# A change to a kernel

A Trainium2 kernel in raw Bass. Each change is traced through the code before it is run; then its result is given, and at the end why.

## The inputs

From the reference program:

~~~python
D_MODEL = 2048
BATCH = 1
SEQ = 256
DEPTH = 1
DEC_BATCH = 1
DEC_SEQ = 1024
PAST_LEN = 512
GRID_W = 64
NA_HEADS = 16
HEAD_DIM = 64
NA_WIDTH = NA_HEADS * HEAD_DIM
POOL_WINDOWS = (2, 4, 8, 16)
N_POOL = len(POOL_WINDOWS)
POOL_WIDTH = D_MODEL // 2
POOL_GROUP = POOL_WIDTH // N_POOL
MIX_WIDTH = NA_WIDTH + POOL_WIDTH
IN_WIDTH = 3 * NA_WIDTH + POOL_WIDTH
NA_MAX_ROWS = 8
NA_COLS = 16
Q_BLOCK_ROWS_MAX = 8
Q_BLOCK_COLS = 16
CTX_Q_BLOCK = 128
N_EXPERTS = 16
EC_CAPACITY_FACTOR = 2
D_EXPERT = 1024
N_MOD = 6
RMS_EPS = 1e-6
NEG_INF = -1e30
kernel_name = "hybrid_na_pool_ec_diffusion_step"
_drawn_inputs = setup_inputs
def setup_inputs(seed: int = 0) -> dict:
    key = jax.random.key(seed)
    ks = jax.random.split(key, 20)
    nrm = lambda k, shape, s: jax.random.normal(k, shape, jnp.float32) * s
    return {
        'x_prompt': nrm(ks[0], (BATCH, SEQ, D_MODEL), 1.0),
        'x_sample': nrm(ks[1], (DEC_BATCH, DEC_SEQ, D_MODEL), 1.0),
        'cache_k': nrm(ks[2], (DEC_BATCH, DEPTH, PAST_LEN, NA_HEADS, HEAD_DIM), 1.0),
        'cache_v': nrm(ks[3], (DEC_BATCH, DEPTH, PAST_LEN, NA_HEADS, HEAD_DIM), 1.0),
        'c': nrm(ks[4], (DEC_BATCH, D_MODEL), 1.0),
        'c_ctx': nrm(ks[5], (D_MODEL,), 1.0),
        'w_mod': nrm(ks[6], (DEPTH, D_MODEL, N_MOD * D_MODEL), D_MODEL ** -0.5),
        'b_mod': nrm(ks[7], (DEPTH, N_MOD * D_MODEL), 0.02),
        'norm_mix': 1.0 + nrm(ks[8], (DEPTH, D_MODEL), 0.02),
        'norm_ffn': 1.0 + nrm(ks[9], (DEPTH, D_MODEL), 0.02),
        'w_in': nrm(ks[10], (DEPTH, D_MODEL, IN_WIDTH), D_MODEL ** -0.5),
        'rpb': nrm(ks[11], (DEPTH, NA_HEADS, 2 * NA_MAX_ROWS - 1, 2 * NA_COLS - 1), 0.1),
        'w_pool': nrm(ks[12], (DEPTH, N_POOL, POOL_GROUP, POOL_GROUP), POOL_GROUP ** -0.5),
        'pool_scale': 1.0 + nrm(ks[13], (DEPTH, POOL_WIDTH), 0.1),
        'w_out': nrm(ks[14], (DEPTH, MIX_WIDTH, D_MODEL), MIX_WIDTH ** -0.5),
        'w_router': nrm(ks[15], (DEPTH, D_MODEL, N_EXPERTS), D_MODEL ** -0.5),
        'w_gate': nrm(ks[16], (DEPTH, N_EXPERTS, D_MODEL, D_EXPERT), D_MODEL ** -0.5),
        'w_up': nrm(ks[17], (DEPTH, N_EXPERTS, D_MODEL, D_EXPERT), D_MODEL ** -0.5),
        'w_down': nrm(ks[18], (DEPTH, N_EXPERTS, D_EXPERT, D_MODEL), D_EXPERT ** -0.5),
        'norm_final': 1.0 + nrm(ks[19], (D_MODEL,), 0.02),
    }
def setup_inputs(seed=0):
    import zlib
    import numpy as np
    out = dict(_drawn_inputs(seed))
    spreads = {}
    factors = {'norm_mix': 2.837,
     'rpb': 8.0,
     'norm_final': 8.427,
     'cache_k': 8.0,
     'cache_v': 8.0,
     'norm_ffn': 4.887}
    for name, (base, spread) in spreads.items():
        noise = np.random.default_rng([zlib.crc32(name.encode()), seed]).standard_normal(out[name].shape)
        drawn = base * np.exp(spread * noise) if base else spread * noise
        out[name] = __import__('jax').numpy.asarray(drawn.astype(out[name].dtype))
    for name, factor in factors.items():
        out[name] = (out[name] * factor).astype(out[name].dtype)
    return out
~~~

## The kernel

This version passes the check below. Parts that the changes do not touch are left out, as marked.

~~~python
from contextlib import ExitStack
import numpy as np
import concourse.bass as bass
from concourse import mybir
ACT = mybir.ActivationFunctionType
ALU = mybir.AluOpType
AX = mybir.AxisListType
F32 = mybir.dt.float32
F32R = mybir.dt.float32r
U32 = mybir.dt.uint32
ds = bass.ds
P = 128
D = 2048
KD = D // P
LAT, CTX = 1024, 256
TOK = LAT + CTX
PAST = 512
H, DH = 16, 64
NA_W = H * DH
IN_W = 4096
MIX_W = 2048
GRID_W, ROWS = 64, 16
WIN_R, WIN_C = 8, 16
QR, QC = 8, 16
KR, KC = 12, 32
NKL = KR * KC
NKEY = NKL + PAST
# ... lines 28 to 31 left out
CAP = CAP_L + CAP_C
# ... lines 33 to 36 left out
TPG = GT // P
CH = 4096
CW = CH // KD
AHEAD = 1
FIRST = 16
COLB = (0, 8, 24, 32)
KIND = (0, 1, 1, 2)
BOFF = (16, 8, 0)
def block_diffusion_step(nc, xcat, condT, bmodT, normmT, normfT, nfin, poolsT, w_mod, w_in, wpool,
                         w_out, wrT, w_gate, w_up, w_down, kcT, vcache, biasE, masks, invcnt, identity,
                         y_prompt, y_sample, new_k, new_v):
    projT = nc.dram_tensor("projT", [IN_W, TOK], F32, kind="Internal").ap()
    mixhi_d = nc.dram_tensor("mixhi", [MIX_W, TOK], F32, kind="Internal").ap()
    mixlo_d = nc.dram_tensor("mixlo", [MIX_W, TOK], F32, kind="Internal").ap()
# ... lines 51 to 53 left out
    with ExitStack() as top:
        def sem(name):
            return top.enter_context(nc.semaphore(name))
        def sb(name, shape, dt=F32):
            return top.enter_context(nc.sbuf_tensor(name, shape, dt))
        ps = top.enter_context(nc.psum_tensor("ps", [P, 8, 512], F32))
        ident = sb("ident", [P, P])
# ... lines 61 to 83 left out
def mod_first(nc, sem, v):
    ps, ident, modT, bmod, cT, nmT, mulT, addT = (v[n] for n in
# ... lines 86 to 94 left out
    with nc.sbuf_tensor("m_raw", [P, 2, CH], F32) as raw, nc.sbuf_tensor("m_row", [2, 2, CW], F32) as row, \
            nc.Block() as block:
        @block.sync
        def _(sp):
# ... lines 99 to 110 left out
        def _(act):
# ... lines 112 to 114 left out
        def _(pe):
# ... lines 116 to 130 left out
        def _(dve):
# ... lines 132 to 147 left out
def input_projection(nc, sem, v):
    ps, ident, modT, bmod, cT, mulT, addT = (v[n] for n in ("ps", "ident", "modT", "bmod", "cT", "mulT", "addT"))
# ... lines 150 to 172 left out
    with ExitStack() as ctx:
        def sb(name, shape, dt=F32):
            return ctx.enter_context(nc.sbuf_tensor(name, shape, dt))
# ... lines 176 to 193 left out
        def _(sp):
# ... lines 195 to 219 left out
        def _(pool):
# ... lines 221 to 231 left out
        def _(act):
            def square(g, t):
# ... lines 234 to 236 left out
                nc.scalar.activation(ps[:, 4:8, :].rearrange("p b n -> p (b n)"), xt[:, t % 2, :], ACT.Square,
                                     accum_out=stat[:, t % 2, 0:1]).then_inc(x_square, 1)
                act.wait_ge(x_rms, g * (3 * TPG) + 3 * t + 1)
                nc.scalar.activation(stat[:, t % 2, 1:2], stat[:, t % 2, 0:1], ACT.Sqrt).then_inc(x_rms, 1)
            def make_hi(g, n, s):
                act.wait_ge(w_loaded[s], g * (8 * NCH) + (n - s) * 8 + 16)
                for q in range(NP):
                    act.wait_ge(piece_used, g * (NCH * NP) + n * NP + (q + 1))
                    nc.scalar.activation(piece(whi, s, q), piece(raw, s, q), ACT.Copy).then_inc(w_hi_made, 1)
# ... lines 246 to 259 left out
        def _(dve):
            for n, (what, credit) in enumerate(((piece_used, SLOTS), (w_lo_made, SLOTS), (sums_read, 4),
                                                (mod_read, 1))):
                nc.vector.memset(tmp[:, 0, 64 * n:64 * n + 64], 0.0).then_inc(what, credit)
            dve.wait_ge(mod_read, 1)
            def scale_tile(g, t):
                st = stat[:, t % 2, :]
                at = g * (3 * TPG) + 3 * t
                dve.wait_ge(x_square, g * TPG + t + 1)
                nc.vector.tensor_scalar(st[:, 0:1], st[:, 0:1], 1.0 / D, EPS, ALU.mult, ALU.add).then_inc(x_rms, 1)
                dve.wait_ge(x_rms, at + 2)
                nc.vector.reciprocal(st[:, 0:1], st[:, 1:2]).then_inc(x_rms, 1)
                dve.wait_ge(x_rms, at + 3)
                nc.vector.tensor_scalar(xt[:, t % 2, :], xt[:, t % 2, :], st[:, 0:1], None, ALU.mult
                                        ).then_inc(x_scaled, 1)
            def modulate_tile(g, t):
                c = g if t >= 3 else 0
                def multiply_add(b):
# ... lines 278 to 286 left out
                    nc.vector.tensor_tensor(t3, t3, a, ALU.add).then_inc(h_step, 1)
                multiply_add(0)
                for b in range(4):
# ... lines 290 to 292 left out
                    nc.vector.tensor_tensor(hlo[:, 4 * b:4 * b + 4, t * P:t * P + P],
                                            tmp[:, b % 2, :].rearrange("p (k n) -> p k n", k=4),
                                            hhi[:, 4 * b:4 * b + 4, t * P:t * P + P].bitcast(F32),
                                            ALU.subtract).then_inc(h_made, 1)
            def make_lo(g, n, s):
                for q in range(NP):
                    dve.wait_ge(w_hi_made, g * (NCH * NP) + n * NP + (q + 1))
                    nc.vector.tensor_tensor(piece(wlo, s, q), piece(raw, s, q), piece(whi, s, q).bitcast(F32),
                                            ALU.subtract).then_inc(w_lo_made, 1)
# ... lines 302 to 307 left out
            def mod_sums(g, n):
                dve.wait_ge(mod_in, g * (NCH * 16) + n * 16 + 16)
                dve.wait_ge(mod_turned, g * NCH + n + AHEAD)
                for k in range(KD):
                    for c in range(2):
                        w = modraw[:, k * CW:(k + 1) * CW]
                        if k == 0:
                            ins = nc.vector.tensor_scalar(acc[:, c, :], w, cT[:, k, c:c + 1], None, ALU.mult)
                        else:
                            dve.wait_ge(mod_step, g * (2 * KD * NCH) + n * (2 * KD) + 2 * (k - 1) + c + 1 + AHEAD)
                            ins = nc.vector.scalar_tensor_tensor(out=acc[:, c, :], in0=w,
                                                                 scalar=cT[:, k, c:c + 1], in1=acc[:, c, :],
                                                                 op0=ALU.mult, op1=ALU.add)
                        ins.then_inc(mod_step, 1)
            def chunk(g, n, s, following=True):
# ... lines 323 to 327 left out
                dve.wait_ge(mod_turned, g * NCH + n + 1 + AHEAD)
                at = g * (2 * NCH) + n * 2 + MB0
                nc.vector.tensor_tensor(modT[:, ds(at, 2), :], ps[:, 4, 0:4].rearrange("p (b c) -> p b c", c=2),
                                        bmod[:, ds(at, 2), :], ALU.add).then_inc(mod_read, 1)
# ... lines 332 to 344 left out
        def _(pe):
            with pe.Fori(0, 2) as g:
                for t in range(TPG):
                    pe.wait_ge(x_scaled, g * TPG + t + 1)
                    for b in range(4):
# ... lines 350 to 353 left out
                        for k in range(4):
                            kk = 4 * b + k
                            last = nc.tensor.transpose(ps[:, b, k * P:k * P + P],
                                                       xt[:, t % 2, kk * P:kk * P + P], ident[:])
                        last.then_inc(x_turned, 1)
                with pe.Fori(0, NCH // 2) as i:
                    pe.wait_ge(h_made, g * (4 * TPG) + 4 * TPG)
                    for s in range(2):
# ... lines 362 to 377 left out
                        pe.wait_ge(mod_step, g * (2 * KD * NCH) + i * (4 * KD) + (s + 1) * 2 * KD + AHEAD)
# ... lines 379 to 383 left out
                                                        start=True, stop=True)
                        last.then_inc(mod_turned, 1)
def attention(nc, sem, v):
    ps, ident, projT = v["ps"], v["ident"], v["projT"]
    J = H // 2
    W = 10
    LW = 8
    U = 2 * W
# ... lines 392 to 397 stand in the diff
    q_hi_made = sem("a_q_hi_made")
    k_hi_made = sem("a_k_hi_made")
    q_lo_made = sem("a_q_lo_made")
    k_lo_made = sem("a_k_lo_made")
    vc_in = [sem(f"a_vc_in{h}") for h in range(2)]
    v_in = sem("a_v_in")
    v_laid = sem("a_v_laid")
    kx_in = sem("a_kx_in")
    bias_in = [sem(f"a_bias_in{h}") for h in range(2)]
# ... lines 407 to 426 stand in the diff
    pool_step = sem("a_pool_step")
    mean_stored = sem("a_mean_stored")
# ... lines 429 to 441 stand in the diff
        mask = sb("mask", [P, 6, NKL])
        brow = sb("brow", [P, 2, 16 * 48])
        bias = sb("bias", [P, 2, 6, NKL])
        vc = sb("vc", [P, PAST // P, P])
        qraw = sb("qraw", [P, TOK])
        kraw = sb("kraw", [P, KCOL])
        q8 = sb("q8", [P, TOK])
        qst = sb("qst", [P, 2, TOK], F32R)
# ... lines 450 to 463 stand in the diff
        inv = sb("inv", [P, TOK])
# ... lines 465 to 474 stand in the diff
                sp.wait_ge(q_lo_made, j * 2 + h)
                sp.wait_ge(k_lo_made, j * 2 + h)
                for half in range(2):
                    f = slice(half * DH, half * DH + DH)
                    sp.dma_start(qraw[f, :], projT[ds(j * P + h * DH, DH), :]).then_inc(kq_in, 16)
                    sp.dma_start(kraw[f, 0:TOK], projT[ds(j * P + (NA_W + h * DH), DH), :]).then_inc(kq_in, 16)
                    sp.dma_start(kraw[f, TOK:KCOL], v["kcT"][ds(j * P + h * DH, DH), :]).then_inc(kq_in, 16)
            def load_cached_values(j, h):
# ... lines 483 to 494 stand in the diff
            for h in range(2):
                sp.dma_start(brow[:, h, :], v["biasE"][h]).then_inc(bias_in[h], 16)
            for h in range(2):
                load_cached_values(0, h)
            sp.dma_start(kx[:], rows(1, 0, LAT, CTX)).then_inc(kx_in, 16)
# ... lines 500 to 529 stand in the diff
            pool.dma_start(pd[:, 0:KD], v["normmT"]).then_inc(mean_stored, 16)
            nc.gpsimd.memset(pu[:], 0.0).then_inc(pool_step, 1)
            def make_lo(j, h):
                pool.wait_ge(k_hi_made, j * 2 + (h + 1))
                nc.gpsimd.tensor_tensor(kll[:, h, :], kraw[:], khh[:, h, :].bitcast(F32), ALU.subtract
                                        ).then_inc(k_lo_made, 1)
# ... lines 536 to 542 stand in the diff
                        a0 = 4 * (1 - rb)
                        nc.gpsimd.tensor_tensor(
                            bias[:, h, 3 * rb + kind, :].rearrange("p (r c) -> p r c", c=KC),
                            b3[:, a0:a0 + KR, BOFF[kind]:BOFF[kind] + KC],
                            mask[:, 3 * rb + kind, :].rearrange("p (r c) -> p r c", c=KC), ALU.add
                        ).then_inc(bias_made, 1)
            make_lo(0, 0)
            pool.wait_ge(mask_in, 16)
# ... lines 551 to 553 left out
            for w in range(len(POOLW)):
                PER = w + 5
                pool.wait_ge(mean_stored, w * 32 + FIRST)
                pool.dma_start(inv[:], v["invcnt"][w:w + 1, :].broadcast_to([P, TOK])).then_inc(u_in, 16)
                base_u = w * (16 + 64) + 16
                with pool.Fori(0, 2) as i:
# ... lines 560 to 562 left out
                    for dst, src, n in SEG:
                        pool.dma_start(pu[:, dst:dst + n],
                                       projT[ds(i * P + (3 * NA_W + 2 * w * P), P), src:src + n]).then_inc(u_in, 16)
                    pool.wait_ge(u_in, i * 32 + (base_u + 32))
                    src = pu[:]
                    lo, hi = 0, PW
                    for m in range(w + 1):
                        a, b = (1, 0) if m == 0 else (1 << (m - 1), 1 << (m - 1))
                        lo, hi = lo + a, hi - b
                        dst = pc[:, m % 2, :]
                        if m:
                            pool.wait_ge(pool_step, i * PER + (steps + m))
                        nc.gpsimd.tensor_tensor(dst[:, lo:hi], src[:, lo - a:hi - a], src[:, lo + b:hi + b], ALU.add
                                                ).then_inc(pool_step, 1)
                        src = dst
                    pool.wait_ge(pool_step, i * PER + (steps + w + 1))
                    other = pc[:, (w + 1) % 2, :]
                    for s0, d0, ln in SEG:
                        nc.gpsimd.tensor_tensor(other[:, s0:s0 + ln], src[:, s0:s0 + ln], inv[:, d0:d0 + ln],
                                                ALU.mult).then_inc(pool_step, 1)
                    pool.wait_ge(pool_step, i * PER + (steps + w + 3))
                    for s0, d0, ln in SEG:
                        nc.gpsimd.tensor_tensor(pd[:, d0:d0 + ln], other[:, s0:s0 + ln], pu[:, s0:s0 + ln],
                                                ALU.subtract).then_inc(pool_step, 1)
                    pool.wait_ge(pool_step, i * PER + (steps + w + 5))
                    pool.dma_start(v["mean_d"][ds(i * P + 2 * w * P, P), :], pd[:]).then_inc(mean_stored, 16)
# ... lines 589 to 594 left out
        def _(act):
            def scale_q(j, h):
                act.wait_ge(kq_in, j * 192 + (96 * h + 96))
                act.wait_ge(q_lo_made, j * 2 + h)
                nc.scalar.activation(q8[:, 0:LAT].rearrange("p (b r c) -> p b r c", b=4, c=QC),
                                     qraw[:, 0:LAT].rearrange("p (r b c) -> p b r c", b=4, c=QC), ACT.Copy,
                                     scale=float(DH) ** -0.5).then_inc(q_scaled, 1)
                nc.scalar.activation(q8[:, LAT:TOK], qraw[:, LAT:TOK], ACT.Copy, scale=float(DH) ** -0.5
                                     ).then_inc(q_scaled, 1)
            def q_high(j, h, units):
                act.wait_ge(scored, units)
# ... lines 606 to 630 stand in the diff
                    nc.scalar.activation(V[:, n, :, :], ps[:, 7, :].rearrange("p (r f) -> p r f", r=4), ACT.Copy
# ... lines 632 to 653 stand in the diff
                        q_high(j, 1, j * U + 1)
                    if u == 11:
# ... lines 656 to 727 stand in the diff
                nc.vector.tensor_copy(khh[:, h, :], kraw[:]).then_inc(k_hi_made, 1)
            def q_low(j, h):
                dve.wait_ge(q_hi_made, j * 2 + (h + 1))
                nc.vector.tensor_tensor(qst[DH:P, h, :], q8[DH:P, :], qst[DH:P, h, :].bitcast(F32), ALU.subtract
# ... lines 732 to 794 stand in the diff
            def values(j, u):
                h, latent, b = unit(u)
                f = slice(h * DH, h * DH + DH)
# ... lines 798 to 832 stand in the diff
            with pe.Fori(0, J) as j:
# ... lines 834 to 843 stand in the diff
    NCH = D // CW
    NP = 4
    SLOTS = 2 * NP
    NG = len(POOLW)
    THIRDS = ((0, 512), (512, 512), (1024, 256))
    pool_consts = sem("o_pool_consts")
    mean_in = [sem(f"o_mean_in{s}") for s in range(2)]
# ... lines 851 to 867 left out
    with nc.sbuf_tensor("gate_row", [P, 2, D], F32) as gate_row:
        with ExitStack() as ctx:
            def sb(name, shape, dt=F32):
                return ctx.enter_context(nc.sbuf_tensor(name, shape, dt))
            wp = sb("wp", [P, 8, 256])
            psc = sb("psc", [P, 8])
            mean = sb("mean", [P, 2, 2, TOK])
            pl = sb("pl", [P, 2, TOK])
            plhi = sb("plhi", [P, 2, TOK], F32R)
            pllo = sb("pllo", [P, 2, TOK], F32R)
            block = ctx.enter_context(nc.Block())
            @block.sync
            def _(sp):
# ... lines 881 to 887 left out
                for g in range(NG):
                    for b in range(2):
# ... lines 890 to 894 left out
                        sp.dma_start(mixhi_d[r:r + P, :], plhi[:, n % 2].bitcast(F32)).then_inc(pooled_stored[n % 2], 16)
                        sp.dma_start(mixlo_d[r:r + P, :], pllo[:, n % 2].bitcast(F32)).then_inc(pooled_stored[n % 2], 16)
# ... lines 897 to 899 left out
            def _(pe):
                for c in range(2):
                    for b in range(4):
                        if c:
                            pe.wait_ge(gate_read, b + 1)
                        for k in range(4):
                            col = modT[:, 32 + 4 * b + k, c:c + 1].broadcast_to([P, P])
                            last = nc.tensor.matmul(ps[:, b, k * P:k * P + P], col, ident[:], start=True, stop=True)
# ... lines 908 to 923 left out
            def _(act):
# ... lines 925 to 932 left out
            def _(dve):
# ... lines 934 to 938 left out
                for n in range(8):
                    for t, (t0, tn) in enumerate(THIRDS):
# ... lines 941 to 943 left out
                        nc.vector.tensor_scalar(pl[:, n % 2, t0:t0 + tn], ps[:, t, 0:tn], psc[:, n:n + 1], None,
                                                ALU.mult).then_inc(pooled_scaled, 1)
# ... lines 946 to 950 left out
        with ExitStack() as ctx:
            def sb(name, shape, dt=F32):
                return ctx.enter_context(nc.sbuf_tensor(name, shape, dt))
# ... lines 954 to 967 left out
            def _(sp):
# ... lines 969 to 971 left out
                sp.sem_inc(y_ready, AHEAD)
# ... lines 973 to 985 left out
            def _(pool):
                def store_y(g, n, s):
                    pool.wait_ge(y_ready, g * (NCH * TPG) + n * TPG + TPG + AHEAD)
# ... lines 989 to 1005 left out
            def _(act):
                with act.Fori(0, 2) as g:
                    with act.Fori(0, NCH // 2) as i:
                        for s in range(2):
                            act.wait_ge(w_loaded[s], g * (NCH * 8) + i * 16 + 16)
                            for q in range(NP):
# ... lines 1012 to 1015 left out
                                nc.scalar.activation(whi[:, s, q * QP:(q + 1) * QP], raw[:, s, q * QP:(q + 1) * QP],
                                                     ACT.Copy).then_inc(w_hi_made, 1)
            @block.vector
            def _(dve):
# ... lines 1020 to 1029 left out
                def add_tile(g, n, t, s):
                    at = g * (NCH * TPG) + n * TPG + t
# ... lines 1032 to 1058 left out
            def _(pe):
# ... lines 1060 to 1077 left out
def router(nc, sem, v):
    ps, ident, modT, nfT, mulT, addT = (v[n] for n in ("ps", "ident", "modT", "nfT", "mulT", "addT"))
# ... lines 1080 to 1101 left out
    with ExitStack() as ctx:
        def sb(name, shape, dt=F32):
            return ctx.enter_context(nc.sbuf_tensor(name, shape, dt))
# ... lines 1105 to 1126 left out
        def _(sp):
# ... lines 1128 to 1134 left out
        def _(pool):
# ... lines 1136 to 1141 left out
        def _(act):
# ... lines 1143 to 1163 left out
        def _(pe):
# ... lines 1165 to 1205 left out
        def _(dve):
# ... lines 1207 to 1215 left out
            def scale_tile(t):
                st = stat[:, t % 2, :]
# ... lines 1218 to 1276 left out
def experts(nc, sem, v):
    ps, ident, modT, mulT, addT = (v[n] for n in ("ps", "ident", "modT", "mulT", "addT"))
# ... lines 1279 to 1312 left out
    with ExitStack() as ctx:
        def sb(name, shape, dt=F32):
            return ctx.enter_context(nc.sbuf_tensor(name, shape, dt))
# ... lines 1316 to 1344 left out
        def _(sp):
# ... lines 1346 to 1358 left out
        def _(pool):
# ... lines 1360 to 1394 left out
        def _(act):
# ... lines 1396 to 1447 left out
        def _(dve):
# ... lines 1449 to 1459 left out
            def build_xs(n, groups):
                for r in groups:
                    k0, k1 = GROUPS[r]
                    nk = k1 - k0
                    turned = ps[:, r % 3, 0:nk * CAP].rearrange("p (k n) -> p k n", k=nk)
# ... lines 1465 to 1498 left out
            def h_low(e, j, b):
                dve.wait_ge(h_hi, e * KF + 2 * j + b + 1)
                hi, full = h[:, 2 * j + b, 0:CAP].bitcast(F32), hf[:, b, :]
# ... lines 1502 to 1559 left out
        def _(pe):
# ... lines 1561 to 1568 left out
            def turn_xs(n, groups, banks_free):
                pe.wait_ge(gathered, n * 32 + 32)
                for r in groups:
# ... lines 1572 to 1576 left out
                    for k in range(k0, k1):
                        at = (k - k0) * CAP
                        nc.tensor.transpose(ps[:, r % 3, at:at + CAP_L], xg_l[:, k * P:k * P + P], ident[:])
                    for k in range(k0, k1):
                        at = (k - k0) * CAP
# ... lines 1582 to 1584 left out
            def expert(e, last_expert=False):
                for c in range(NCH):
                    s = c % 2
                    done = e * EP + c * NP + SLOTS
                    if c < NUP:
# ... lines 1590 to 1593 left out
                        for b in range(2):
# ... lines 1595 to 1597 left out
                            for k in range(KD):
                                if k % 8 == 0:
                                    pe.wait_ge(w_lo_made, done + 2 * b + k // 8 + 1)
                                at = k * CW + b * P
# ... lines 1602 to 1634 left out
def final_norm(nc, sem, v):
# ... lines 1636 to 1644 left out
    with ExitStack() as ctx:
        def sb(name, shape, dt=F32):
            return ctx.enter_context(nc.sbuf_tensor(name, shape, dt))
# ... lines 1648 to 1654 left out
        def _(sp):
# ... lines 1656 to 1662 left out
        def _(pool):
            for t in range(NT):
                pool.wait_ge(y_made, t + 1)
                rows = v["y_sample"][t * P:t * P + P, :] if t * P < LAT else v["y_prompt"][t * P - LAT:t * P - LAT + P, :]
# ... lines 1667 to 1670 left out
        def _(act):
# ... lines 1672 to 1680 left out
        def _(dve):
            dve.wait_ge(gain_in, 16)
            for t in range(NT):
                st = stat[:, t % 2, :]
# ... lines 1685 to 1699 left out
    for rb in range(2):
# ... lines 1701 to 1710 left out
    rows = []
# ... lines 1712 to 1764 left out
~~~

## The check

Each version is built for the chip and then run in the instruction-level simulator with its race detector on. The run must end, and the outputs must be finite and agree with the reference within bounds. A version can fail by a data race, a semaphore race, a deadlock, NaN or inf, wrong values, a read of memory that it has not written, or a refusal by the build. The simulator fills memory that was never written with NaN and refuses most reads of bytes that still belong to an earlier tile.

## Change 1, to the kernel above

~~~diff
--- before.py
+++ after.py
@@ -392,6 +392,7 @@
     CB = CTX // P
     KCOL = TOK + PAST
     NB = 5
+    OWN = 512 - NKL
     mask_in = sem("a_mask_in")
     kq_in = sem("a_kq_in")
     q_scaled = sem("a_q_scaled")
@@ -407,20 +408,20 @@
     bias_made = sem("a_bias_made")
     scored = sem("a_scored")
     maxed = sem("a_maxed")
+    biased = sem("a_biased")
     negmax_ready = sem("a_negmax_ready")
     exped = sem("a_exped")
-    summed = sem("a_summed")
     inverted = sem("a_inverted")
-    probs_ready = sem("a_probs_ready")
     turned = sem("a_turned")
-    copied_a = sem("a_copied_a")
-    copied_b = sem("a_copied_b")
+    copied = sem("a_copied")
     valued = sem("a_valued")
+    out_scaled = sem("a_out_scaled")
+    out_turned = sem("a_out_turned")
     out_hi = sem("a_out_hi")
     out_lo = sem("a_out_lo")
     batch_turned = sem("a_batch_turned")
     batch_read = sem("a_batch_read")
-    att_stored = [sem(f"a_att_stored{h}") for h in range(2)]
+    att_stored = sem("a_att_stored")
     newk_stored = sem("a_newk_stored")
     newv_stored = sem("a_newv_stored")
     u_in = sem("a_u_in")
@@ -429,13 +430,12 @@
     PADL = 8
     SEG = ((PADL, 0, LAT), (PADL + LAT + 2 * PADL, LAT, CTX))
     PW = LAT + CTX + 4 * PADL
+    ORDER = [(True, 0), (True, 1), (True, 2), (True, 3), (False, 0), (True, 4), (True, 5), (True, 6), (True, 7), (False, 1)]
     def unit(u):
         h, w = divmod(u % U, W)
-        return (h, True, w) if w < LW else (h, False, w - LW)
+        return (h, *ORDER[w])
     def lat_before(u):
-        return LW * (u // W) + min(u % W, LW)
-    def maxed_before(u):
-        return u + lat_before(u)
+        return LW * (u // W) + sum(latent for latent, _ in ORDER[:u % W])
     with ExitStack() as ctx:
         def sb(name, shape, dt=F32):
             return ctx.enter_context(nc.sbuf_tensor(name, shape, dt))
@@ -450,14 +450,14 @@
         khh = sb("khh", [P, 2, KCOL], F32R)
         kll = sb("kll", [P, 2, KCOL], F32R)
         vT = sb("vT", [P, TOK])
-        vL = sb("vL", [P, 4 * 512 + CTX])
+        vL = sb("vL", [P, 4, KC * ROWS])
         kx = sb("kx", [P, CTX])
         V = sb("V", [P, 4, 4, P])
         Vx = sb("Vx", [P, CB, P])
         Kx = sb("Kx", [P, CB, P])
-        T = sb("T", [P, 2, NKL])
         pr = sb("pr", [P, 4, NKEY])
         prT = sb("prT", [P, 2, NKEY])
+        pairs = sb("a_pairs", [P, W, P])
         athi = sb("athi", [P, TOK], F32R)
         atlo = sb("atlo", [P, TOK], F32R)
         st = sb("a_st", [P, 4, 8])
@@ -465,10 +465,21 @@
         pu = sb("pu", [P, PW])
         pc = sb("pc", [P, 2, PW])
         pd = sb("pd", [P, TOK])
-        BATCH_AT = {12 + 2 * n: n for n in range(4)}
+        BATCH_AT = {12: 0, 14: 1, 17: 2, 19: 3}
         block = ctx.enter_context(nc.Block())
         def rows(section, j, first=0, n=TOK):
             return projT[ds(j * P + section * NA_W, P), first:first + n]
+        def scores_of(u):
+            return ps[:, 2 * (u % 2):2 * (u % 2) + 2, :].rearrange("p b n -> p (b n)")
+        turned_pair = ps[:, 7, 0:P]
+        def tokens_of(t, w):
+            latent, b = ORDER[w]
+            if not latent:
+                return t[:, LAT + b * P:LAT + b * P + P]
+            cb, rb = b // 2, b % 2
+            return t[:, 0:LAT].rearrange("p (r c) -> p r c", c=GRID_W)[:, rb * QR:rb * QR + QR, cb * QC:cb * QC + QC]
+        def as_tokens(t, w):
+            return t.rearrange("p (r c) -> p r c", c=QC) if ORDER[w][0] else t
         @block.sync
         def _(sp):
             def load_head(j, h):
@@ -483,12 +494,9 @@
                 sp.dma_start(vc[:, :, h * DH:h * DH + DH],
                              v["vcache"][:, ds(j * P + h * DH, DH)].rearrange("(b p) f -> p b f", p=P)
                              ).then_inc(vc_in[h], 16)
-            def store_outputs(j, h):
-                f = slice(h * DH, h * DH + DH)
-                for dst, src in ((v["mixhi_d"], athi), (v["mixlo_d"], atlo)):
-                    sp.dma_start(dst[ds(j * P + h * DH, DH), :], src[f, :].bitcast(F32)).then_inc(att_stored[h], 16)
-            for s in (out_lo, valued, turned, probs_ready, att_stored[0], att_stored[1], newk_stored):
-                sp.sem_inc(s, AHEAD)
+            for s, credit in ((out_scaled, AHEAD), (valued, AHEAD), (turned, AHEAD), (att_stored, AHEAD),
+                              (newk_stored, AHEAD), (out_turned, W), (out_lo, AHEAD)):
+                sp.sem_inc(s, credit)
             load_head(0, 0)
             sp.dma_start(vT[:], rows(2, 0)).then_inc(v_in, 16)
             sp.dma_start(mask[:], v["masks"]).then_inc(mask_in, 16)
@@ -500,30 +508,27 @@
             with sp.Fori(0, J) as j:
                 load_head(j, 1)
                 sp.wait_ge(batch_read, j * NB + NB)
-                sp.wait_ge(v_laid, j * 5 + 5)
                 sp.dma_start(vT[:], rows(2, j + 1)).then_inc(v_in, 16)
                 sp.dma_start(v["new_v"][:, ds(j * P, P)].rearrange("(b p) f -> p b f", p=P), Vx[:]
                              ).then_inc(newv_stored, 16)
+                sp.dma_start(kx[:], rows(1, j + 1, LAT, CTX)).then_inc(kx_in, 16)
                 for h in range(2):
                     sp.wait_ge(bias_made, j * 12 + 6 * (h + 1))
                     sp.dma_start(brow[:, h, :], v["biasE"][ds(j * 2 + 2 + h, 1)].rearrange("a p n -> (a p) n")
                                  ).then_inc(bias_in[h], 16)
                 load_head(j + 1, 0)
-                sp.wait_ge(batch_read, j * NB + (NB + 1))
-                sp.wait_ge(out_lo, j * U + W + AHEAD)
-                store_outputs(j, 0)
-                load_cached_values(j + 1, 0)
-                sp.wait_ge(batch_read, j * NB + 2 * NB)
+                sp.wait_ge(valued, j * U + W + AHEAD)
                 sp.dma_start(v["new_k"][:, ds(j * P, P)].rearrange("(b p) f -> p b f", p=P), Kx[:]
                              ).then_inc(newk_stored, 16)
-                sp.dma_start(kx[:], rows(1, j + 1, LAT, CTX)).then_inc(kx_in, 16)
+                load_cached_values(j + 1, 0)
+                sp.wait_ge(out_lo, j * W + W + AHEAD)
+                for dst, src in ((v["mixhi_d"], athi), (v["mixlo_d"], atlo)):
+                    sp.dma_start(dst[ds(j * P, P), :], src[:].bitcast(F32)).then_inc(att_stored, 16)
                 load_cached_values(j + 1, 1)
-                sp.wait_ge(out_lo, j * U + U + AHEAD)
-                store_outputs(j, 1)
             for s, n in ((kq_in, 96 * (2 * J + 1)), (v_in, 16 * (J + 1)), (kx_in, 16 * (J + 1)),
                          (vc_in[0], 16 * (J + 1)), (vc_in[1], 16 * (J + 1)), (bias_in[0], 16 * (J + 1)),
                          (bias_in[1], 16 * (J + 1)), (newk_stored, 16 * J + AHEAD),
-                         (newv_stored, 16 * J), (att_stored[0], 32 * J + AHEAD), (att_stored[1], 32 * J + AHEAD)):
+                         (newv_stored, 16 * J), (att_stored, 32 * J + AHEAD)):
                 sp.wait_ge(s, n)
         @block.gpsimd
         def _(pool):
@@ -536,7 +541,7 @@
             def make_bias(j, h, first=False):
                 pool.wait_ge(bias_in[h], j * 16 + 16)
                 if not first:
-                    pool.wait_ge(maxed, (j - 1) * maxed_before(U) + maxed_before(W * h + LW))
+                    pool.wait_ge(biased, (j - 1) * (2 * LW) + LW * (h + 1))
                 b3 = brow[:, h, :].rearrange("p (a b) -> p a b", b=48)
                 for rb in range(2):
                     for kind in range(3):
@@ -606,25 +611,28 @@
                 act.wait_ge(q_scaled, j * 4 + (2 * h + 2))
                 nc.scalar.activation(qst[:, h, :], q8[:], ACT.Copy).then_inc(q_hi_made, 1)
             def exps(j, u):
-                s = u % 2
                 act.wait_ge(negmax_ready, j * U + (u + 1))
                 if u >= 3:
                     act.wait_ge(turned, j * U + (u - 3) + AHEAD)
                 sums = st[:, u % 4, :]
                 if unit(u)[1]:
-                    nc.scalar.activation(pr[:, u % 4, 0:NKL], T[:, s, :], ACT.Exp, bias=sums[:, 2:3],
-                                         accum_out=sums[:, 3:4])
-                    nc.scalar.activation(pr[:, u % 4, NKL:NKEY], ps[:, 2 + s, :], ACT.Exp, bias=sums[:, 2:3],
-                                         accum_out=sums[:, 4:5]).then_inc(exped, 1)
+                    nc.scalar.activation(pr[:, u % 4, 0:NKEY], scores_of(u)[:, OWN:OWN + NKEY], ACT.Exp,
+                                         bias=sums[:, 2:3], accum_out=sums[:, 3:4]).then_inc(exped, 1)
                 else:
-                    nc.scalar.activation(pr[:, u % 4, 0:CTX], ps[:, 2 + s, 0:CTX], ACT.Exp, bias=sums[:, 2:3],
-                                         accum_out=sums[:, 5:6]).then_inc(exped, 1)
-            def copy_a(j, u):
+                    nc.scalar.activation(pr[:, u % 4, 0:CTX], scores_of(u)[:, 512:512 + CTX], ACT.Exp,
+                                         bias=sums[:, 2:3], accum_out=sums[:, 3:4]).then_inc(exped, 1)
+            def copy_turned(j, u):
                 act.wait_ge(turned, j * U + (u + 1) + AHEAD)
                 if u:
                     act.wait_ge(valued, j * U + (u - 1) + AHEAD)
-                n = 512 if unit(u)[1] else CTX
-                nc.scalar.activation(prT[:, u % 2, 0:n], ps[:, 4, 0:n], ACT.Copy).then_inc(copied_a, 1)
+                n = NKEY if unit(u)[1] else CTX
+                nc.scalar.activation(prT[:, u % 2, 0:n], ps[:, 4:6, :].rearrange("p b n -> p (b n)")[:, 0:n], ACT.Copy
+                                     ).then_inc(copied, 1)
+            def pair_high(j, w):
+                act.wait_ge(out_turned, j * W + (w + 1 + W))
+                if w == 0:
+                    act.wait_ge(att_stored, j * 32 + AHEAD)
+                nc.scalar.activation(tokens_of(athi, w), as_tokens(turned_pair, w), ACT.Copy).then_inc(out_hi, 1)
             def read_batch(j, n, first=False):
                 act.wait_ge(batch_turned, j * NB + (n + 1))
                 if n < 4:
@@ -632,22 +640,33 @@
                                          ).then_inc(batch_read, 1)
                 else:
                     if not first:
-                        act.wait_ge(newk_stored, (j - 1) * 16 + AHEAD)
+                        act.wait_ge(newk_stored, j * 16 + AHEAD)
                         act.wait_ge(newv_stored, j * 16)
                     nc.scalar.activation(Kx[:], ps[:, 7, 0:CTX].rearrange("p (b f) -> p b f", b=CB), ACT.Copy)
                     nc.scalar.activation(Vx[:], ps[:, 7, CTX:2 * CTX].rearrange("p (b f) -> p b f", b=CB), ACT.Copy
                                          ).then_inc(batch_read, 1)
+            def lay_values(j, n):
+                if n == 0:
+                    act.wait_ge(v_in, j * 16 + 16)
+                    act.wait_ge(batch_turned, j * NB)
+                nc.scalar.activation(vL[:, n, :].rearrange("p (r c) -> p r c", c=KC),
+                                     vT[:, 0:LAT].rearrange("p (r c) -> p r c", c=GRID_W)[:, :, COLB[n]:COLB[n] + KC],
+                                     ACT.Copy).then_inc(v_laid, 1)
             scale_q(0, 0)
             q_high(0, 0, 0)
+            for n in range(4):
+                lay_values(0, n)
             for n in range(NB):
                 read_batch(0, n, True)
             for u in range(3):
                 exps(0, u)
-            copy_a(0, 0)
+            copy_turned(0, 0)
             with act.Fori(0, J) as j:
                 for u in range(U):
-                    copy_a(j, u + 1)
+                    copy_turned(j, u + 1)
                     exps(j, u + 3)
+                    if u > W:
+                        pair_high(j, u - W - 1)
                     if u == 0:
                         scale_q(j, 1)
                     if u == 1:
@@ -656,72 +675,49 @@
                         scale_q(j + 1, 0)
                     if u == 12:
                         q_high(j + 1, 0, j * U + W)
+                    if 5 <= u < 9:
+                        lay_values(j + 1, u - 5)
                     if u in BATCH_AT:
                         read_batch(j + 1, BATCH_AT[u])
                 read_batch(j + 1, 4)
+                pair_high(j, W - 1)
         @block.vector
         def _(dve):
             def stats(j, u):
-                s = u % 2
                 h, latent, b = unit(u)
-                m = maxed_before(u)
                 maxima = st[:, u % 4, :]
                 if u % W == 0:
                     dve.wait_ge(bias_made, j * 12 + 6 * (u // W + 1))
                 dve.wait_ge(scored, j * U + (u + 1))
                 n = 512 if latent else CTX
-                nc.vector.tensor_reduce(maxima[:, 1:2], ps[:, 2 + s, 0:n], AX.X, ALU.max).then_inc(maxed, 1)
+                nc.vector.tensor_reduce(maxima[:, 1:2], scores_of(u)[:, 512:512 + n], AX.X, ALU.max).then_inc(maxed, 1)
                 if latent:
-                    nc.vector.tensor_tensor_reduce(T[:, s, :], ps[:, s, 0:NKL],
-                                                   bias[:, h, 3 * (b % 2) + KIND[b // 2], :], 1.0,
-                                                   -3.0e38, ALU.add, ALU.max, maxima[:, 0:1]).then_inc(maxed, 1)
-                    dve.wait_ge(maxed, j * maxed_before(U) + (m + 2))
+                    own = scores_of(u)[:, OWN:512]
+                    nc.vector.tensor_tensor_reduce(own, own, bias[:, h, 3 * (b % 2) + KIND[b // 2], :], 1.0,
+                                                   -3.0e38, ALU.add, ALU.max, maxima[:, 0:1]).then_inc(biased, 1)
+                dve.wait_ge(maxed, j * U + (u + 1))
+                if latent:
+                    dve.wait_ge(biased, j * (2 * LW) + (lat_before(u) + 1))
                     nc.vector.tensor_scalar(maxima[:, 2:3], maxima[:, 0:1], maxima[:, 1:2], -1.0, ALU.max, ALU.mult
                                             ).then_inc(negmax_ready, 1)
                 else:
-                    dve.wait_ge(maxed, j * maxed_before(U) + (m + 1))
                     nc.vector.tensor_scalar(maxima[:, 2:3], maxima[:, 1:2], -1.0, None, ALU.mult
                                             ).then_inc(negmax_ready, 1)
-            def normalise(j, u):
-                s = u % 4
-                latent = unit(u)[1]
+            def output(j, u):
+                h, w = divmod(u, W)
+                s = st[:, u % 4, :]
                 dve.wait_ge(exped, j * U + (u + 1))
-                if latent:
-                    nc.vector.tensor_tensor(st[:, s, 5:6], st[:, s, 3:4], st[:, s, 4:5], ALU.add
-                                            ).then_inc(summed, 1)
-                    dve.wait_ge(summed, j * (2 * LW) + (lat_before(u) + 1))
-                if u >= 2:
-                    dve.wait_ge(probs_ready, j * U + (u - 2) + AHEAD)
-                nc.vector.reciprocal(st[:, s, 6:7], st[:, s, 5:6]).then_inc(inverted, 1)
+                nc.vector.reciprocal(s[:, 4:5], s[:, 3:4]).then_inc(inverted, 1)
+                if h == 0:
+                    dve.wait_ge(out_turned, j * W + (w + 1))
                 dve.wait_ge(inverted, j * U + (u + 1))
-                n = NKEY if latent else CTX
-                nc.vector.tensor_scalar(pr[:, s, 0:n], pr[:, s, 0:n], st[:, s, 6:7], None, ALU.mult
-                                        ).then_inc(probs_ready, 1)
-            def output(j, u):
-                h, latent, b = unit(u)
-                f = slice(h * DH, h * DH + DH)
                 dve.wait_ge(valued, j * U + (u + 1) + AHEAD)
-                if latent:
-                    cb, rb = b // 2, b % 2
-                    hi, lo = (a[f, 0:LAT].rearrange("p (r c) -> p r c", c=GRID_W)
-                              [:, rb * QR:rb * QR + QR, cb * QC:cb * QC + QC] for a in (athi, atlo))
-                    src = ps[f, 6, 0:P].rearrange("p (r c) -> p r c", c=QC)
-                else:
-                    hi, lo = (a[f, LAT + b * P:LAT + b * P + P] for a in (athi, atlo))
-                    src = ps[f, 6, 0:P]
-                if u % W == 0:
-                    dve.wait_ge(att_stored[h], j * 32 + AHEAD)
-                nc.vector.tensor_copy(hi, src).then_inc(out_hi, 1)
-                dve.wait_ge(out_hi, j * U + (u + 1))
-                nc.vector.tensor_tensor(lo, src, hi.bitcast(F32), ALU.subtract).then_inc(out_lo, 1)
-            def lay_values(j):
-                dve.wait_ge(v_in, j * 16 + 16)
-                dve.wait_ge(batch_turned, j * NB)
-                for cb in range(4):
-                    nc.vector.tensor_copy(vL[:, cb * 512:cb * 512 + 512].rearrange("p (r c) -> p r c", c=KC),
-                                          vT[:, 0:LAT].rearrange("p (r c) -> p r c", c=GRID_W)
-                                          [:, :, COLB[cb]:COLB[cb] + KC]).then_inc(v_laid, 1)
-                nc.vector.tensor_copy(vL[:, 4 * 512:], vT[:, LAT:TOK]).then_inc(v_laid, 1)
+                nc.vector.tensor_scalar(pairs[:, w, h * DH:h * DH + DH], ps[:, 6, 0:DH],
+                                        s[:, 4:5], None, ALU.mult).then_inc(out_scaled, 1)
+            def pair_low(j, w):
+                dve.wait_ge(out_hi, j * W + (w + 1))
+                nc.vector.tensor_tensor(tokens_of(atlo, w), as_tokens(turned_pair, w),
+                                        tokens_of(athi, w).bitcast(F32), ALU.subtract).then_inc(out_lo, 1)
             def k_high(j, h, units):
                 dve.wait_ge(kq_in, j * 192 + (96 * h + 96))
                 dve.wait_ge(scored, units)
@@ -732,63 +728,49 @@
                                         ).then_inc(q_lo_made, 1)
             k_high(0, 0, 0)
             q_low(0, 0)
-            lay_values(0)
-            def copy_b(j, u):
-                if unit(u)[1]:
-                    dve.wait_ge(turned, j * U + (u + 1) + AHEAD)
-                    if u:
-                        dve.wait_ge(valued, j * U + (u - 1) + AHEAD)
-                    nc.vector.tensor_copy(prT[:, u % 2, 512:NKEY], ps[:, 5, 0:NKEY - 512]).then_inc(copied_b, 1)
-            stats(0, 0)
-            stats(0, 1)
-            normalise(0, 0)
-            stats(0, 2)
-            normalise(0, 1)
-            copy_b(0, 0)
+            for u in range(3):
+                stats(0, u)
             with dve.Fori(0, J) as j:
                 for u in range(U):
                     stats(j, u + 3)
-                    copy_b(j, u + 1)
-                    normalise(j, u + 2)
+                    if u > W:
+                        pair_low(j, u - W - 1)
                     output(j, u)
                     if u == 2:
                         k_high(j, 1, j * U + 1)
                     if u in (4, 14):
                         q_low(j + u // 10, 1 - u // 10)
-                    if u == 5:
-                        lay_values(j + 1)
                     if u == 12:
                         k_high(j + 1, 0, j * U + W)
+                pair_low(j, W - 1)
         @block.tensor
         def _(pe):
             def scores(j, u):
-                s = u % 2
                 h, latent, b = unit(u)
                 if u >= 2:
                     pe.wait_ge(exped, j * U + (u - 1))
                 if u % W == 0:
                     pe.wait_ge(q_lo_made, j * 2 + (u // W + 1))
                     pe.wait_ge(k_lo_made, j * 2 + (u // W + 1))
+                out = scores_of(u)
                 if latent:
                     q = qst[:, h, b * P:b * P + P]
                     for n, k in enumerate((khh, kll)):
                         kw = k[:, h, 0:LAT].rearrange("p (r c) -> p r c", c=GRID_W)[
                             :, 4 * (b % 2):4 * (b % 2) + KR, COLB[b // 2]:COLB[b // 2] + KC]
-                        nc.tensor.matmul(ps[:, s, 0:NKL], q, kw, start=(n == 0), stop=(n == 1))
+                        nc.tensor.matmul(out[:, OWN:512], q, kw, start=(n == 0), stop=(n == 1))
                     for n, k in enumerate((khh, kll)):
-                        last = nc.tensor.matmul(ps[:, 2 + s, :], q, k[:, h, TOK:KCOL], start=(n == 0), stop=(n == 1))
+                        last = nc.tensor.matmul(out[:, 512:1024], q, k[:, h, TOK:KCOL], start=(n == 0), stop=(n == 1))
                 else:
                     for n, k in enumerate((khh, kll)):
-                        last = nc.tensor.matmul(ps[:, 2 + s, 0:CTX], qst[:, h, LAT + b * P:LAT + b * P + P],
+                        last = nc.tensor.matmul(out[:, 512:512 + CTX], qst[:, h, LAT + b * P:LAT + b * P + P],
                                                 k[:, h, LAT:TOK], start=(n == 0), stop=(n == 1))
                 last.then_inc(scored, 1)
             def turn(j, u):
-                latent = unit(u)[1]
                 if u:
-                    pe.wait_ge(copied_a, j * U + u)
-                    pe.wait_ge(copied_b, j * (2 * LW) + lat_before(u))
-                pe.wait_ge(probs_ready, j * U + (u + 1) + AHEAD)
-                for c in range(NKEY // P if latent else CB):
+                    pe.wait_ge(copied, j * U + u)
+                pe.wait_ge(exped, j * U + (u + 1))
+                for c in range(NKEY // P if unit(u)[1] else CB):
                     last = nc.tensor.transpose(ps[:, 4 + c // 4, (c % 4) * P:(c % 4) * P + P],
                                                pr[:, u % 4, c * P:c * P + P], ident[:])
                 last.then_inc(turned, 1)
@@ -798,35 +780,40 @@
                 if u % W == 0:
                     pe.wait_ge(vc_in[h], j * 16 + 16)
                     pe.wait_ge(batch_read, j * NB + (NB - 1))
-                if u == LW:
+                if u == 4:
                     pe.wait_ge(batch_read, j * NB + NB)
-                pe.wait_ge(copied_a, j * U + (u + 1))
+                pe.wait_ge(copied, j * U + (u + 1))
                 if latent:
-                    pe.wait_ge(copied_b, j * (2 * LW) + (lat_before(u) + 1))
                     tiles = [V[:, b // 2, b % 2 + c, f] for c in range(3)]
                     tiles += [vc[:, c, f] for c in range(PAST // P)]
                 else:
                     tiles = [Vx[:, c, f] for c in range(CB)]
-                pe.wait_ge(out_lo, j * U + u + AHEAD)
+                pe.wait_ge(out_scaled, j * U + u + AHEAD)
                 for c, t in enumerate(tiles):
-                    last = nc.tensor.matmul(ps[f, 6, 0:P], t, prT[:, u % 2, c * P:c * P + P],
+                    last = nc.tensor.matmul(ps[:, 6, 0:DH], prT[:, u % 2, c * P:c * P + P], t,
                                             start=(c == 0), stop=(c == len(tiles) - 1))
                 last.then_inc(valued, 1)
-            def batch(j, n, first=False):
+            def turn_pair(j, w, batches):
+                pe.wait_ge(out_scaled, j * U + (W + w + 1) + AHEAD)
+                pe.wait_ge(out_lo, j * W + w + AHEAD)
+                pe.wait_ge(batch_read, j * NB + (NB + batches))
+                nc.tensor.transpose(turned_pair, pairs[:, w, :], ident[:]).then_inc(out_turned, 1)
+            def batch(j, n, pairs_before=None):
                 pe.wait_ge(batch_read, j * NB + n)
-                if n == 0:
-                    pe.wait_ge(v_laid, j * 5 + 5)
+                if pairs_before is not None:
+                    pe.wait_ge(out_lo, pairs_before + AHEAD)
                 if n < 4:
-                    tiles = [vL[:, n * 512 + rg * P:n * 512 + rg * P + P] for rg in range(4)]
+                    pe.wait_ge(v_laid, j * 4 + (n + 1))
+                    tiles = [vL[:, n, rg * P:rg * P + P] for rg in range(4)]
                 else:
-                    pe.wait_ge(kx_in, 16 if first else j * 16)
+                    pe.wait_ge(kx_in, j * 16 + 16)
                     tiles = [kx[:, b * P:b * P + P] for b in range(CB)]
-                    tiles += [vL[:, 4 * 512 + b * P:4 * 512 + b * P + P] for b in range(CB)]
+                    tiles += [vT[:, LAT + b * P:LAT + b * P + P] for b in range(CB)]
                 for c, t in enumerate(tiles):
                     last = nc.tensor.transpose(ps[:, 7, c * P:c * P + P], t, ident[:])
                 last.then_inc(batch_turned, 1)
             for n in range(NB):
-                batch(0, n, True)
+                batch(0, n)
             for u in range(3):
                 scores(0, u)
             turn(0, 0)
@@ -834,10 +821,13 @@
                 for u in range(U):
                     scores(j, u + 3)
                     turn(j, u + 1)
+                    if u > W:
+                        turn_pair(j, u - W - 1, sum(at < u for at in BATCH_AT))
                     values(j, u)
                     if u in BATCH_AT:
-                        batch(j + 1, BATCH_AT[u])
-                batch(j + 1, 4)
+                        batch(j + 1, BATCH_AT[u], j * W + (u - W))
+                batch(j + 1, 4, j * W + (W - 1))
+                turn_pair(j, W - 1, NB)
 def output_projection(nc, sem, v):
     ps, ident, modT = v["ps"], v["ident"], v["modT"]
     xcat, w_out, y_d, mean_d, mixhi_d, mixlo_d = (v[n] for n in ("xcat", "w_out", "y_d", "mean_d", "mixhi_d", "mixlo_d"))
~~~

### Trace

1. Diff, hunk by hunk.
 - `OWN = 512 - NKL` = 128.
 - Semaphores: `biased`, `copied`, `out_scaled`, `out_turned` added; `summed`, `probs_ready`, `copied_a/b` removed; `att_stored` becomes one.
 - `ORDER` puts context units at w = 4 and 9; `lat_before` counts the latent units before u.
 - Tiles: `vL` [P,4,512], `T` gone, `pairs` [P,10,128] new; `BATCH_AT` {12,14,17,19}.
 - Helpers: `scores_of` (banks 0-1 or 2-3), `turned_pair` (bank 7, columns 0:128), `tokens_of`, `as_tokens`.
 - SP: credits, `kx` load moved, `new_k` store and output store rearranged, final waits.
 - Pool: `make_bias` waits on `biased`.
 - ACT: one Exp, `copy_turned`, `pair_high`, `lay_values`, a later `newk_stored` wait.
 - DVE: bias added in place in PSUM; `output` scales into `pairs`; `pair_low`.
 - PE: scores banks, `turn`, swapped `values` operands, `turn_pair`, `batch`.

2. Scores layout. Own scores go to `out[:, OWN:512]`, 384 columns ending one bank. Cached scores fill `512:1024`, the next bank. Each matmul stays in one bank. Exp reads `OWN:OWN+NKEY` = 128:1024, all written. Context units write and read 512:768. Is the in-place `tensor_tensor_reduce(own, own, bias...)` legal? It has one PSUM input, one SBUF input, and an fp32 PSUM output. The Trainium skill's PSUM page permits one PSUM tensor input and 4-byte writes by VectorE, so it is.

3. Bank reuse. `scores(j,u)` waits `exped >= j*U + (u-1)`, so unit u-2, the last user of the pair, is exped. Exp waits `negmax_ready`, which follows `maxed` (jU+u+1) and `biased` (16j+lat_before+1). Unit 22: `lat_before` = 16+2 = 18, wait 16j+19, and stats of the next pair's third latent is the 19th. Unit 5: `lat_before` = 4, wait 5, correct. PE, DVE and ACT therefore take each pair of banks in turn.

4. `make_bias(j,h)` waits `(j-1)*16 + 8*(h+1)`: all eight latent reads of that head in the previous trip. Could Pool starve? For h=1 the last latent is unit 18, issued in DVE step 15; scores(20) is PE step 17 and stats(j+1,10) is later. Lines 560 to 562 and 589 to 594, which hold the loop calls, are left out. For either order of low part and bias, steps 5 and 15 come before the PE steps 7 and 17 that need the low parts.

5. `pr`, `st`, `prT` slots. `exps(u)` waits `turned >= jU+u-3+1`: turns through u-4 are done, the last reader of `pr[u%4]`. `turn` now waits `exped` directly. `stats(u+3)` reuses the `st` slot of u-1, whose `output(u-1)` is earlier on DVE and waited `exped`. `output` writes column 4 and waits `inverted` before using it as a scalar, as the Trainium skill's Vector page demands. `copy_turned(u)` waits `valued >= jU+u-1+1`: values through u-2. It reads flat 0:896 of banks 4-5, and seven transposes fill exactly that. `turn(u)` waits `copied >= jU+u`. Closed.

6. Values. `matmul(ps[:, 6, 0:DH], prT chunk, t)` gives [queries, 64] = prT.T @ V, with contraction over 128 keys. The scalar 1/sum is now per query on the partition axis, which matches `s[:,4:5]`. Transposing `pairs[:, w, :]` gives features h*64+d on partitions, the rows `mixhi_d[j*P...]` expects. Both halves of `pairs[:,w]` are written: h=0 at u=w, h=1 at u=10+w; `turn_pair` waits `out_scaled >= jU+W+w+1+1`, which is output(10+w).

7. Is `pairs` overwritten early? Output with h=0 waits `out_turned >= jW+w+1`. With the credit of 10, trip j=1, w=0 waits 11: credit plus the first turn. Trip 0 waits at most 10. Closed by the credit.

8. Can different increments satisfy the credited waits? SP issues out_scaled, valued, turned, att_stored, newk_stored, out_turned, out_lo. The first values needs `copied`, which needs turned >= 2, hence the turned credit after the valued credit. The first `turn_pair` needs `out_lo >= 1`, issued after the out_turned credit; the first `pair_low` needs that turn. `att_stored` waits 1, 33, ...: a full 32 per trip, and the next stores start only after later `out_lo`. No ambiguous wait.

9. Bank 7 is shared by batches and pairs. At u=12 PE runs `turn_pair(w=1)`, waiting out_lo >= 10j+2 and batch_read >= 5j+5; then batch 0 waits out_lo >= 10j+2+1, so pair 1 has been read. At u=13 `turn_pair(w=2)` counts one batch and waits 5j+6. At u=19 w=8 waits 5j+8, then batch 3 waits out_lo 10j+10. Batch 4 waits nine pairs; the last pair waits 5j+10 and out_lo 10j+10. ACT reads first and `pair_low` waits `out_hi`, so ACT and DVE never meet in the bank.

10. V overwrites. Batch 0 replaces V[:,0], last used at u=10,11; batch 1 at 14 replaces blocks used at 12,13; batch 2 at 17 those of 15,16; batch 3 at 19 those of 17,18. Each batch follows `values(u)` on PE and ACT waits `batch_turned`. Vx is read at u=19; batch 4 comes after it. Unit 4 waits batch_read 5j+5 for the new Vx.

11. vT, vL, kx. With the SP wait on `v_laid` removed, can the vT load overtake ACT's reads? SP waits batch_read 5j+5; batches 0-3 waited `v_laid`, and batch 4 is the PE reader of vT's tail, so the chain covers both. `lay_values(j+1,0)` waits v_in 16(j+1)+16 and batch_turned 5(j+1), protecting vL. `kx` loads after the same batch_read; batch(j+1,4) waits kx_in 16(j+1)+16. Kx then holds pair j in trip j, and `new_k` columns j*P agree; `read_batch(j+1,4)` waits newk 16(j+1)+1 and newv 16(j+1).

12. Deadlock walk at step 12. PE scores(15) needs exped 14 and turn(13) needs copied 13, both done by ACT step 11. DVE stats(15), ACT exps(15), PE turn_pair(1), ACT pair_high(1), DVE pair_low(1), PE batch 0, ACT read_batch: each waits only on items before it. At the trip end: batch 4, read_batch 4 (newk stored after unit 9), turn_pair 9, pair_high 9, pair_low 9, in the same order on all queues. SP's out_lo wait of 10j+11 ends there; head (j+1,0), vT and kx were loaded before it, and head (j+1,1) is needed only afterwards. No cycle.

13. Output store. `pair_high(j,0)` waits att_stored 32j+1; `pair_low` follows it through out_hi, so athi and atlo are both protected. Each w writes distinct tokens, all ten covering 1280. `vc` half 0 reloads after unit 9 is valued, half 1 after all pairs.

14. Space: 5120 added, 3072+1024 removed, net +1024 bytes. The attention tiles printed come to 179,712 bytes against about 212,992, leaving room for small persistent tiles, some of whose declarations are left out.

15. Weighing. No fault was found. The riskiest new access is `turn_pair` writing bank 7 between batches; it closes with `pe.wait_ge(batch_read, j * NB + (NB + batches))` and the out_lo waits. Remaining doubt is the builder's view of the in-place PSUM reduce. The forecast is a pass.

Verdict before the run: it passes the check (chance of passing: 87 in 100).

### Result

The version passed the check. It also gave the right result on a Trainium2 chip.

## Why change 1 passed

A near version failed with a data race:

~~~text
PsumBankConflict: PSUM bank conflict (core 0): DVE READ(ps) and the earlier PE WRITE(ps) both use PSUM bank 6, partitions 0-31, and nothing orders them: the earlier instruction is PE instruction #6791 and engine DVE is only synchronized with PE instructions through #6777.
Prior Instruction I-3828 :  PE Matmult out=[dt.float32@ps_set+3136:[[4096, 128], [1, 64]]] in=[dt.float32@vc_set+128:[[512, 128], [1, 64]], dt.float32@prT_set+1408:[[1792, 128], [1, 128]]] start_tensor_calc=False stop_tensor_calc=False tile_size=(128, 128) tile_position=(0, 0) 
[cut]
~~~

From that version to this one (the hunks that bear on the fault; 7 others are left out):

~~~diff
--- before.py
+++ after.py
@@ -472,6 +472,5 @@
         def scores_of(u):
             return ps[:, 2 * (u % 2):2 * (u % 2) + 2, :].rearrange("p b n -> p (b n)")
-        def turned_pair(w):
-            return ps[:, 6, P + (w % 2) * P:2 * P + (w % 2) * P]
+        turned_pair = ps[:, 7, 0:P]
         def tokens_of(t, w):
             latent, b = ORDER[w]
@@ -715,9 +713,9 @@
                 dve.wait_ge(inverted, j * U + (u + 1))
                 dve.wait_ge(valued, j * U + (u + 1) + AHEAD)
-                nc.vector.tensor_scalar(pairs[:, w, h * DH:h * DH + DH], ps[:, 6, (u % 2) * DH:(u % 2) * DH + DH],
+                nc.vector.tensor_scalar(pairs[:, w, h * DH:h * DH + DH], ps[:, 6, 0:DH],
                                         s[:, 4:5], None, ALU.mult).then_inc(out_scaled, 1)
             def pair_low(j, w):
                 dve.wait_ge(out_hi, j * W + (w + 1))
-                nc.vector.tensor_tensor(tokens_of(atlo, w), as_tokens(turned_pair(w), w),
+                nc.vector.tensor_tensor(tokens_of(atlo, w), as_tokens(turned_pair, w),
                                         tokens_of(athi, w).bitcast(F32), ALU.subtract).then_inc(out_lo, 1)
             def k_high(j, h, units):
@@ -791,16 +789,18 @@
                 else:
                     tiles = [Vx[:, c, f] for c in range(CB)]
-                if u:
-                    pe.wait_ge(out_scaled, j * U + (u - 1) + AHEAD)
+                pe.wait_ge(out_scaled, j * U + u + AHEAD)
                 for c, t in enumerate(tiles):
-                    last = nc.tensor.matmul(ps[:, 6, (u % 2) * DH:(u % 2) * DH + DH], prT[:, u % 2, c * P:c * P + P], t,
+                    last = nc.tensor.matmul(ps[:, 6, 0:DH], prT[:, u % 2, c * P:c * P + P], t,
                                             start=(c == 0), stop=(c == len(tiles) - 1))
                 last.then_inc(valued, 1)
-            def turn_pair(j, w):
+            def turn_pair(j, w, batches):
                 pe.wait_ge(out_scaled, j * U + (W + w + 1) + AHEAD)
-                pe.wait_ge(out_lo, j * W + (w + 1))
-                nc.tensor.transpose(turned_pair(w), pairs[:, w, :], ident[:]).then_inc(out_turned, 1)
-            def batch(j, n, first=False):
+                pe.wait_ge(out_lo, j * W + w + AHEAD)
+                pe.wait_ge(batch_read, j * NB + (NB + batches))
+                nc.tensor.transpose(turned_pair, pairs[:, w, :], ident[:]).then_inc(out_turned, 1)
+            def batch(j, n, pairs_before=None):
                 pe.wait_ge(batch_read, j * NB + n)
+                if pairs_before is not None:
+                    pe.wait_ge(out_lo, pairs_before + AHEAD)
                 if n < 4:
                     pe.wait_ge(v_laid, j * 4 + (n + 1))
~~~

The place most exposed is bank 6, which PE writes in `values` and DVE reads in `output`. The passing code keeps one region there, `ps[:, 6, 0:DH]`. Before each matmul group PE executes `pe.wait_ge(out_scaled, j * U + u + AHEAD)`. With the credit of 1, that requires u outputs of the current trip, so `output(j, u - 1)` has finished reading.

The near version alternated two 64-column halves and waited only for `j * U + (u - 1) + AHEAD`, that is, outputs through u-2. Its message shows a matmul to `ps_set+3136`. Since 3136 = 6*512 + 64, this is bank 6, column 64, an odd unit. The read is likely `output` of the preceding unit at columns 0 to 63; the message does not print the DVE instruction. The near version also kept `turned_pair` in bank 6, a further unguarded reader there.

The deciding rule is in the message and in the Trainium skill's PSUM page: two engines must be ordered per bank and quadrant, and disjoint columns do not help.

Moving pairs to bank 7 makes them share with the batches. There `pe.wait_ge(batch_read, j * NB + (NB + batches))` and `pe.wait_ge(out_lo, pairs_before + AHEAD)` order both directions.

The trace in hindsight. The forecast was right. Step 9 carried most of it: its values recount, with batch 0 at `out_lo` 10j+3, batch 3 at 10j+10 and the last pair at `batch_read` 5j+10. Step 14's 179,712 bytes also recounts. The gap is in step 6: it checks the operand order of `values` but never tests the wait on `out_scaled` before the rewrite of bank 6, which is the hand-off that the near version broke. Step 4 leaned on the left-out Pool loop, lines 560 to 562 and 589 to 594, and step 14 on left-out persistent tiles. The pass settles both for the simulator and the build, and the in-place PSUM reduce named in step 15; the chip run also gave the right result.

To carry over. When a matmul's output and its reader on another engine are rearranged within one PSUM bank, count whether the wait before each new write covers the immediately preceding read. Alternating column halves of the same bank is not double buffering.
